# A change to a kernel

A Trainium2 kernel in raw Bass. Each change is traced through the code before it is run; then its result is given, and at the end why.

## The inputs

From the reference program:

~~~python
D_MODEL = 1024
BATCH = 1
SEQ = 1024
DEPTH = 1
D_MIX = D_MODEL
LRU_WIDTH = D_MIX // 2
LRU_BLOCKS = 8
LRU_BLOCK = LRU_WIDTH // LRU_BLOCKS
CONV_WIDTH = 4
LRU_C = 8.0
ATT_HEAD_DIM = 64
ATT_WIDTH = D_MIX - LRU_WIDTH
ATT_HEADS = ATT_WIDTH // (2 * ATT_HEAD_DIM)
ATT_V_DIM = 2 * ATT_HEAD_DIM
Q_BLOCK = 128
ROPE_THETA = 10000.0
D_FF = 4 * D_MODEL
NORM_EPS = 1e-6
IN_COLS = 2 * LRU_WIDTH + 3 * ATT_WIDTH
kernel_name = "hymba_style_rglru_diffattn_layer"
_drawn_inputs = setup_inputs
def setup_inputs(seed: int = 0) -> dict:
    key = jax.random.key(seed)
    ks = jax.random.split(key, 24)
    f32 = jnp.float32
    L = DEPTH
    def nrm(k, shape, scale):
        return jax.random.normal(k, shape, f32) * scale
    def gain(k, n):
        return 1.0 + 0.02 * jax.random.normal(k, (L, n), f32)
    u = jax.random.uniform(ks[10], (L, LRU_WIDTH), f32, 0.9, 0.999)
    a0 = u ** (1.0 / LRU_C)
    lru_lambda = jnp.log(a0) - jnp.log1p(-a0)
    return {
        "x": jax.random.normal(ks[0], (BATCH, SEQ, D_MODEL), f32),
        "norm_mix_pre": gain(ks[1], D_MODEL),
        "w_in": nrm(ks[2], (L, D_MODEL, IN_COLS), D_MODEL ** -0.5),
        "conv_w": nrm(ks[3], (L, CONV_WIDTH, LRU_WIDTH), CONV_WIDTH ** -0.5),
        "conv_b": nrm(ks[4], (L, LRU_WIDTH), 0.01),
        "w_gate_a": nrm(ks[5], (L, LRU_BLOCKS, LRU_BLOCK, LRU_BLOCK), LRU_BLOCK ** -0.5),
        "b_gate_a": nrm(ks[6], (L, LRU_WIDTH), 0.01),
        "w_gate_x": nrm(ks[7], (L, LRU_BLOCKS, LRU_BLOCK, LRU_BLOCK), LRU_BLOCK ** -0.5),
        "b_gate_x": nrm(ks[8], (L, LRU_WIDTH), 0.01),
        "lru_lambda": lru_lambda,
        "lambda_q1": nrm(ks[11], (L, ATT_HEAD_DIM), 0.1),
        "lambda_k1": nrm(ks[12], (L, ATT_HEAD_DIM), 0.1),
        "lambda_q2": nrm(ks[13], (L, ATT_HEAD_DIM), 0.1),
        "lambda_k2": nrm(ks[14], (L, ATT_HEAD_DIM), 0.1),
        "att_head_norm": gain(ks[15], ATT_V_DIM),
        "w_out": nrm(ks[16], (L, D_MIX, D_MODEL), D_MIX ** -0.5),
        "norm_mix_post": gain(ks[17], D_MODEL),
        "norm_mlp_pre": gain(ks[18], D_MODEL),
        "w_up": nrm(ks[19], (L, D_MODEL, D_FF), D_MODEL ** -0.5),
        "w_down": nrm(ks[20], (L, D_FF, D_MODEL), D_FF ** -0.5),
        "norm_mlp_post": gain(ks[21], D_MODEL),
    }
def setup_inputs(seed=0):
    import zlib
    import numpy as np
    out = dict(_drawn_inputs(seed))
    spreads = {}
    factors = {'b_gate_a': 64.0,
     'b_gate_x': 64.0,
     'att_head_norm': 4.179,
     'norm_mix_post': 10.267,
     'norm_mlp_pre': 40.568,
     'norm_mlp_post': 54.55,
     'conv_b': 5.164}
    for name, (base, spread) in spreads.items():
        noise = np.random.default_rng([zlib.crc32(name.encode()), seed]).standard_normal(out[name].shape)
        drawn = base * np.exp(spread * noise) if base else spread * noise
        out[name] = __import__('jax').numpy.asarray(drawn.astype(out[name].dtype))
    for name, factor in factors.items():
        out[name] = (out[name] * factor).astype(out[name].dtype)
    return out
~~~

## The kernel

This version passes the check below. Parts that the changes do not touch are left out, as marked.

~~~python
import math
from contextlib import ExitStack
import numpy as np
import concourse.bass as bass
from concourse import mybir
F32 = mybir.dt.float32
F32R = mybir.dt.float32r
ACT = mybir.ActivationFunctionType
ALU = mybir.AluOpType
AX = mybir.AxisListType
P = 128
D = 1024
T = 1024
KC = D // P
TT = T // P
HALF = 512
# ... lines 17 to 31 left out
N_OUT = 16
P_VA = N_LRU
P_VB = P_VA + N_V
P_QK = P_VB + N_V
P_OUT = P_QK + N_QK
# ... lines 37 to 43 stand in the diff
A11, S2, S1, S3, A12, S4, A22 = range(7)
C_GPRE, C_GMLP = 0, KC
C_CONVW = 2 * KC
C_CONVB = C_CONVW + TAPS * LC
C_BA = C_CONVB + LC
# ... lines 49 to 52 left out
def build(nc, x, weights, gate_weights, columns, lam_rows, post_gains, rope, constants, out):
    with ExitStack() as ctx:
        ctx.enter_context(nc.allow_non_contiguous_dma(reason="small parameters"))
        base = (nc.sbuf_base + 63) // 64 * 64
        KB = 1024
        at_x = base
        at_y = at_x + 64 * KB
        at_v = at_y + 64 * KB
        at_w = at_v + 32 * KB
        at_s = at_w + 24 * KB
        at_c = at_s + 20 * KB
        def sb(name, shape, dt, offset):
            return nc.alloc_sbuf_tensor_at(name, shape, dt, offset=offset)
        xh = sb("xh", [P, KC, T], F32R, at_x)
        xl = sb("xl", [P, KC, T], F32R, at_x + 32 * KB)
        yacc = [sb("yacc0", [P, 4, D], F32, at_x + 16 * KB), sb("yacc1", [P, 4, D], F32, at_x + 48 * KB)]
        x_b = sb("x_b", [P, KC, T], F32, at_x)
        yh = sb("yh", [P, KC, T], F32R, at_y)
# ... lines 71 to 82 left out
        raw = [sb(f"raw{s}", [P, D], F32, at_w + 4 * s * KB) for s in range(2)]
        wh = [sb(f"wh{s}", [P, D], F32R, at_w + (8 + 4 * s) * KB) for s in range(2)]
        wl = [sb(f"wl{s}", [P, D], F32R, at_w + (16 + 4 * s) * KB) for s in range(2)]
# ... lines 86 to 92 left out
        gwl = sb("gwl", [P, 2, P], F32R, at_s + 17 * KB)
        cos_t = sb("cos_t", [P, 2, T], F32, at_s)
        q_sb = sb("q_sb", [P, 2, T], F32, at_s + 8 * KB)
        q_rot = sb("q_rot", [P, T], F32, at_s + 16 * KB)
        wt = [sb("wt0", [P, TT - 2, 2 * P], F32, at_v + 16 * KB), sb("wt1", [P, TT, 2 * P], F32, at_v + 22 * KB)]
        o_sq = sb("o_sq", [P, 2, 2 * P], F32, at_v + 30 * KB)
        diag = [sb("diag01", [P, 2, T], F32, at_x + 40 * KB), sb("diag23", [P, 2, T], F32, at_s)]
        g_post = sb("g_post", [P, D], F32, at_s)
        junk = sb("junk", [P, 2, D], F32, at_s + 8 * KB)
# ... lines 102 to 120 stand in the diff
        end_l = sb("end_l", [P, 2, T], F32R, at_y + 40 * KB)
        g_out = sb("g_out", [P, D], F32, at_y + 48 * KB)
        out_junk = sb("out_junk", [P, D], F32, at_y + 52 * KB)
        small_at = [at_c]
        def small(name, shape, dt=F32):
# ... lines 126 to 140 left out
        mean_sq = small("mean_sq", [P, 5, TT])
        var = small("var", [P, TT])
        root = small("root", [P, TT])
# ... lines 144 to 161 left out
        def bank(b):
            return pair[b // 2][:, HALF * (b % 2):HALF * (b % 2) + HALF]
# ... lines 164 to 170 left out
        def sem(name):
            return ctx.enter_context(nc.semaphore(name))
# ... lines 173 to 177 left out
        raw_loaded = [sem(f"raw_loaded{s}") for s in range(2)]
        w_hi = sem("w_hi")
        w_lo = sem("w_lo")
# ... lines 181 to 265 left out
        t_hi = sem("t_hi")
        t_lo = sem("t_lo")
        s_made = sem("s_made")
        block_hi = sem("block_hi")
# ... lines 270 to 275 stand in the diff
        relu_done = sem("relu_done")
        act_hi = sem("act_hi")
        relu_sq = sem("relu_sq")
        act_lo = sem("act_lo")
        down_done = sem("down_done")
        y_added = sem("y_added")
        fin_sq = sem("fin_sq")
        fin_var = sem("fin_var")
        fin_root = sem("fin_root")
        g_out_loaded = sem("g_out_loaded")
        fin_gained = sem("fin_gained")
        fin_done = sem("fin_done")
        fin_half = sem("fin_half")
        half_done = sem("half_done")
        half_added = sem("half_added")
        stored = sem("stored")
        block = ctx.enter_context(nc.Block())
        def mm3(pe, o, a_hi, a_lo, b_hi, b_lo, first, last):
            pe.matmul(o, a_hi, b_hi, start=first, stop=False)
            pe.matmul(o, a_hi, b_lo, start=False, stop=False)
# ... lines 296 to 301 stand in the diff
        head_sums = bank(6)[:, 2 * P:2 * P + TT * HEADS]
        lru_mix = [22, 24, 26, 28]
        head_mix = [29, 31]
        EARLY_NORM = 2 * TT
# ... lines 306 to 313 left out
        MERGED = GROUPS - 2
# ... lines 315 to 331 left out
        def late_out(j):
            if j < 2:
                return xl[:, 4 * j:4 * j + 2, 0:HALF], xl[:, 4 * j + 2:4 * j + 4, 0:HALF]
            return yh[:, 4 * j - 8:4 * j - 6, HALF:T], yh[:, 4 * j - 6:4 * j - 4, HALF:T]
        late = [(0, 1), (2,), (3,)]
# ... lines 337 to 347 stand in the diff
        def _(sp):
            for t in range(TT):
                if t == TT // 2 - 1:
# ... lines 351 to 360 stand in the diff
            t = TT - 1
            sp.wait_ge(fin_done, TT)
            sp.dma_start(out[0, P * t:P * t + P, 0:HALF], h_sb[:, t, 0:HALF]).then_inc(stored, 16)
            sp.wait_ge(fin_half, 1)
            sp.dma_start(out[0, P * t:P * t + P, HALF:D], h_sb[:, t, HALF:D]).then_inc(stored, 16)
            sp.wait_ge(stored, 16 * (TT + 1))
        @block.gpsimd
        def _(pool):
# ... lines 369 to 420 left out
        def _(pe):
# ... lines 422 to 425 left out
            def feature_bank(slot, o, rh, rl, hf, split_from=None):
                tok = slice(HALF * hf, HALF * hf + HALF)
# ... lines 428 to 436 left out
            def token_piece(slot, j, tiles, bank0, bank_read=None, chunk=lambda k: k, parts=range(2)):
                for kk in parts:
                    k = 2 * j + kk
                    w_cols = slice(HALF * kk, HALF * kk + HALF)
                    for n, t in enumerate(tiles):
                        tok = slice(P * t, P * t + P)
# ... lines 443 to 457 left out
            def gate_products(c):
                pe.wait_ge(xc_lo, c + 1)
                for g in range(2):
                    for hf in range(2):
                        tok = slice(HALF * hf, HALF * hf + HALF)
# ... lines 463 to 513 left out
            def project(n):
                for c in range(chunks_done[0], chunks_done[0] + n):
# ... lines 516 to 526 left out
                    tok = slice(HALF * hf, HALF * hf + HALF)
# ... lines 528 to 604 left out
            def out_part(j, tiles):
                pe.wait_ge(w_lo, P_OUT + j + 1)
                pe.wait_ge(lru_mixed, LC)
                for kk in range(2):
                    k = 2 * j + kk
                    w_cols = slice(HALF * kk, HALF * kk + HALF)
                    for t in tiles:
                        if k == 0:
                            pe.wait_ge(exped, 2 * (steps - 1) + t // 2 + 1)
                        tok = slice(P * t, P * t + P)
# ... lines 615 to 676 left out
            def late_tiles(tiles, order):
                for j in order:
                    w_h, w_l = late_out(j)
                    pe.wait_ge(w_lo, P_UP - 4 + j + 1)
                    for n in tiles:
                        tok = slice(P * (4 + n), P * (4 + n) + P)
# ... lines 683 to 690 left out
            for j in range(2, 4):
                pe.wait_ge(w_lo, P_OUT + j + 1)
# ... lines 693 to 698 left out
            for quarter in range(1, 3):
                for j in range(4):
                    pe.wait_ge(w_lo, P_OUT + 4 * quarter + j + 1)
# ... lines 702 to 707 left out
            first_half_transposes(range(4, KC))
            def up(g2):
                for cc in range(2):
                    pe.wait_ge(w_lo, 2 * g2 + (P_UP - 2) + cc + 1)
# ... lines 712 to 734 stand in the diff
                    pe.wait_ge(bank_taken, taken(i))
                product_part(bank(0), A11, yh[:, k1, b1], yl[:, k1, b1], i, True, True).then_inc(product, 1)
                product_part(bank(3), S2, t_h[1], t_l[1], i, True, True).then_inc(product, 1)
                product_part(bank(1), S1, t_h[0], t_l[0], i, True, True).then_inc(product, 1)
# ... lines 739 to 758 stand in the diff
                    if t >= 2 or not (isinstance(g, int) and g == 0):
                        pe.wait_ge(y_added, 8 * g + t - 1)
                    tok = slice(P * t, P * t + P)
                    for hf in range(2):
                        o = pair[2 + t % 2][:, HALF * hf:HALF * hf + HALF]
                        d = slice(HALF * hf, HALF * hf + HALF)
                        for cc in range(2):
                            mm = mm3(pe, o, xh[:, cc, tok], xl[:, cc, tok], wdh[:, cc, d], wdl[:, cc, d], cc == 0,
                                     cc == 1)
                    mm.then_inc(down_done, 1)
            def last_part(t, hf, n):
                tok = slice(P * t, P * t + P)
                d = slice(HALF * hf, HALF * hf + HALF)
                for cc in range(2):
                    w_hi_part, w_lo_part = (wh[cc], wl[cc]) if n else (wdh[:, cc, :], wdl[:, cc, :])
                    a_hi, a_lo = (end_h, end_l) if n else (xh, xl)
                    mm = mm3(pe, pair[last_pair(t)][:, d], a_hi[:, cc, tok], a_lo[:, cc, tok], w_hi_part[:, d],
                             w_lo_part[:, d], n == 0 and cc == 0, n == 1 and cc == 1)
# ... lines 777 to 783 stand in the diff
                    else:
                        pe.wait_ge(bank_taken, taken(GROUPS - FIRST_W))
# ... lines 786 to 792 stand in the diff
                    mm.then_inc(down_done, 1)
                for t in range(4, TT):
                    pe.wait_ge(y_added, 8 * MERGED + t - 3)
                    for hf in range(2):
# ... lines 797 to 800 left out
                    mm.then_inc(down_done, 1)
            for cc in range(2):
                pe.wait_ge(w_lo, P_UP + cc + 1)
                feature_bank(cc, bank(2 * cc), yh, yl, 0, 16).then_inc(up_done, 1)
                late_transposes(2 * cc)
            for cc in range(2):
                feature_bank(cc, bank(2 * cc + 1), yh, yl, 1, 32).then_inc(up_done, 1)
# ... lines 808 to 821 stand in the diff
        def _(act):
            def hi(p, dst, slot_wait=None):
                s = slot_wait[2]
                act.wait_ge(raw_loaded[s], slot_wait[3])
                if slot_wait[0] is not None:
                    act.wait_ge(slot_wait[0], slot_wait[1])
                act.activation(dst, raw[s][:, :], ACT.Copy).then_inc(w_hi, 1)
# ... lines 829 to 838 left out
            def x_square(t):
# ... lines 840 to 842 left out
                act.activation(u_t[:, t % 2, :], x_sb[:, t, :], ACT.Square,
                               accum_out=mean_sq[:, 0, t:t + 1]).then_inc(squares, 1)
# ... lines 845 to 859 left out
            act.activation(root[:, :], var[:, :], ACT.Sqrt).then_inc(root_ready, 1)
# ... lines 861 to 951 left out
            def exp_step(s):
                i = s % TT
                for m in range(2):
# ... lines 955 to 957 left out
                    act.activation(probs[:, s % 2, m, 0:P * (i + 1)], score_bank(s, m)[:, 0:P * (i + 1)], ACT.Exp,
                                   bias=negmax[:, s % 2, m:m + 1],
                                   accum_out=sum1[:, s % 2:s % 2 + 1] if m else sum0[:, s:s + 1]
# ... lines 961 to 1018 left out
            def y_squares(quarter, tiles=range(4)):
                for n in tiles:
# ... lines 1021 to 1026 left out
                    act.activation(relu[:, done % 2, :], o, ACT.Square,
                                   accum_out=mean_sq[:, 4 if quarter % 2 else 1, t:t + 1]).then_inc(y_squared, 1)
            def h_square(n):
# ... lines 1030 to 1032 left out
                act.activation(junk[:, n % 2, :], h_sb[:, n, :], ACT.Square,
                               accum_out=mean_sq[:, 2, n:n + 1]).then_inc(h_squared, 1)
# ... lines 1035 to 1094 left out
            def act_unit(g, par, cc, hf):
                first = isinstance(g, int) and g == 0
                n, slot = (2 * hf + cc, cc) if first else (4 * g + 2 * cc + hf, hf)
                act.wait_ge(up_done, n + 1)
                if not (first and hf == 0):
                    act.wait_ge(act_lo, n - 1)
                act.activation(relu[:, slot, :], bank(2 * cc + hf), ACT.Relu).then_inc(relu_done, 1)
                act.wait_ge(relu_done, n + 1)
                act.activation(xh[:, 2 * par + cc, HALF * hf:HALF * hf + HALF], relu[:, slot, :],
                               ACT.Square).then_inc(act_hi, 1)
            def t_highs(first, last):
                for n in range(first, last):
# ... lines 1107 to 1126 stand in the diff
            def act_high(dst, hf):
                for cc in range(2):
                    act.activation(dst[:, cc, HALF * hf:HALF * hf + HALF], quad[2 * cc + hf][:, :],
                                   ACT.Copy).then_inc(act_hi, 1)
            def act_highs(g, copies=False):
                for hf in range(2):
                    if copies:
                        first_sums(4 * hf)
# ... lines 1135 to 1142 stand in the diff
                    act.activation(yacc[t // 4][:, t % 4, :], pair[2 + t % 2][:, :], ACT.Copy).then_inc(y_added, 1)
            def relus(g):
                for n in range(4):
                    act.wait_ge(up_done, 4 * g + n + 1)
                    if g > 1:
# ... lines 1148 to 1153 left out
            for cc in range(2):
                act_unit(0, 0, cc, 1)
                hi(None, wh[cc][:, :], (up_done, 3 + cc, cc, 16 * (P_UP // 2 + 2)))
            act.wait_ge(h_squared, TT)
            for cc in range(2):
                hi(None, wdh[:, cc, :], (None, None, cc, 16 * (P_UP // 2 + 3)))
            t_highs(0, 3)
            relus(1)
# ... lines 1162 to 1199 stand in the diff
            def link(ins):
                chain[0] += 1
                ins.then_inc(dve_chain, 1)
                dve.wait_ge(dve_chain, chain[0])
            def lo(dst, src_hi, s, n):
                dve.wait_ge(w_hi, n)
                dve.tensor_tensor(dst, raw[s][:, :], src_hi.bitcast(F32), ALU.subtract).then_inc(w_lo, 1)
            def lo_early(p):
                lo(wl[p % 2][:, :], wh[p % 2][:, :], p % 2, p + 1)
            def rsqrt_pre(sums, v, n, signal):
                dve.tensor_scalar(v, sums, 1.0 / n, EPS, ALU.mult, ALU.add).then_inc(signal, 1)
# ... lines 1211 to 1217 left out
            def split_lo(n, dst_h, dst_l, gain0, b):
# ... lines 1219 to 1221 left out
                dve.scalar_tensor_tensor(dst_l[:, k, cols_], bank(b), cols[:, gain0 + k:gain0 + k + 1],
                                         dst_h[:, k, cols_].bitcast(F32), ALU.mult,
                                         ALU.subtract).then_inc(tr_lo, 1)
# ... lines 1225 to 1236 left out
            for n, t in enumerate((6, 7)):
                dve.wait_ge(x_loaded[t], 16)
                dve.tensor_tensor_reduce(out=u_t[:, 2 + n, :], in0=x_sb[:, t, :], in1=x_sb[:, t, :], scale=1.0,
                                         scalar=0.0, op0=ALU.mult, op1=ALU.add,
                                         accum_out=mean_sq[:, 0, t:t + 1]).then_inc(squares_v, 1)
# ... lines 1242 to 1466 left out
            def late_lo(j):
                p = P_UP - 4 + j
                w_h, w_l = late_out(j)
# ... lines 1470 to 1484 left out
            first = slice(0, 4)
# ... lines 1486 to 1529 left out
            def act_unit(g, par, cc, hf):
                first = isinstance(g, int) and g == 0
# ... lines 1532 to 1536 left out
                tok = slice(HALF * hf, HALF * hf + HALF)
                dve.tensor_tensor(xl[:, 2 * par + cc, tok], relu[:, slot, :], xh[:, 2 * par + cc, tok].bitcast(F32),
                                  ALU.subtract).then_inc(act_lo, 1)
            def sum_step(g, t):
                dve.wait_ge(down_done, 8 * g + t + 1)
                if isinstance(g, int) and g == 1 and t == 0:
                    dve.wait_ge(y_added, TT)
                y = yacc[t // 4][:, t % 4, :]
                dve.tensor_tensor(y, y, pair[2 + t % 2][:, :], ALU.add).then_inc(y_added, 1)
# ... lines 1546 to 1576 stand in the diff
                dve.wait_ge(product, 8 * i + 3)
                dve.wait_ge(bank_taken, taken(i) + 1)
                dve.tensor_tensor(u5[:, :], u2[:, :], bank(1), ALU.add).then_inc(bank_taken, 1)
                dve.wait_ge(product, 8 * i + 4)
# ... lines 1581 to 1588 stand in the diff
                dve.wait_ge(product, 8 * i + 6)
                dve.tensor_tensor(quad[1][:, :], u5[:, :], bank(1), ALU.add).then_inc(bank_taken, 1)
                square(1, i)
                dve.wait_ge(product, 8 * i + 7)
                dve.tensor_tensor(quad[2][:, :], quad[2][:, :], bank(2), ALU.add).then_inc(bank_taken, 1)
                square(2, i)
                dve.wait_ge(product, 8 * i + 8)
                dve.tensor_tensor(quad[3][:, :], quad[3][:, :], bank(3), ALU.add).then_inc(bank_taken, 1)
                square(3, i)
            def act_lows(dst_h, dst_l, g, hf):
                for cc in range(2):
                    tok = slice(HALF * hf, HALF * hf + HALF)
                    dve.wait_ge(act_hi, 4 * g + 2 * hf + cc + 1)
                    dve.tensor_tensor(dst_l[:, cc, tok], quad[2 * cc + hf][:, :], dst_h[:, cc, tok].bitcast(F32),
                                      ALU.subtract).then_inc(act_lo, 1)
            def down_window(i):
# ... lines 1605 to 1628 stand in the diff
            def input_blocks():
                f = (yh, yl)
                b1, b2, k1, k2 = slice(0, HALF), slice(HALF, T), slice(0, J), slice(J, 2 * J)
                def y(n, k, b):
# ... lines 1633 to 1635 left out
                link(dve.tensor_tensor(t_f[0], y(0, k1, b2), y(1, k1, b2), ALU.add))
                link(dve.tensor_tensor(t_f[0], t_f[0], y(0, k1, b1), ALU.subtract))
                dve.tensor_tensor(t_f[0], t_f[0], y(1, k1, b1), ALU.subtract).then_inc(t_raw, 1)
                link(dve.tensor_tensor(t_f[2], y(0, k2, b2), y(1, k2, b2), ALU.add))
                dve.wait_ge(t_raw, 1)
                dve.tensor_tensor(t_f[1], t_f[2], t_f[0], ALU.subtract).then_inc(t_raw, 1)
                link(dve.tensor_tensor(t_f[2], t_f[2], y(0, k1, b2), ALU.subtract))
                dve.tensor_tensor(t_f[2], t_f[2], y(1, k1, b2), ALU.subtract).then_inc(t_raw, 1)
                t_split(0, 1)
                t_split(2, 3)
            def last_input_block():
                k2, b1 = slice(J, 2 * J), slice(0, HALF)
                dve.wait_ge(up_done, 4 * FIRST_W)
                link(dve.tensor_tensor(t_f[3], yh[:, k2, b1].bitcast(F32), yl[:, k2, b1].bitcast(F32), ALU.add))
                dve.wait_ge(t_raw, 2)
                dve.tensor_tensor(t_f[3], t_f[3], t_f[1], ALU.subtract).then_inc(t_raw, 1)
# ... lines 1652 to 1659 left out
            for cc in range(2):
                act_unit(0, 0, cc, 1)
                lo(wl[cc][:, :], wh[cc][:, :], cc, P_UP + 2 + cc + 1)
            down_lo(0, True)
            input_blocks()
            squares_of(1)
            for cc in range(2):
                lo(wl[cc][:, :], wh[cc][:, :], cc, P_UP + 6 + cc + 1)
            for hf in range(2):
# ... lines 1669 to 1685 stand in the diff
                dve.wait_ge(down_done, 8 * MERGED + t + 1)
                dve.tensor_tensor(y, y, pair[last_pair(t)][:, :], ALU.add).then_inc(y_added, 1)
            def last_half_sum(hf):
                t = TT - 1
                y = yacc[t // 4][:, t % 4, HALF * hf:HALF * hf + HALF]
                o = pair[last_pair(t)][:, HALF * hf:HALF * hf + HALF]
                if hf == 0:
                    dve.wait_ge(half_done, 1)
                    dve.tensor_tensor(y, y, o, ALU.add).then_inc(half_added, 1)
                else:
                    dve.wait_ge(down_done, 8 * MERGED + t + 1)
                    dve.tensor_tensor(y, y, o, ALU.add).then_inc(y_added, 1)
# ... lines 1698 to 1728 stand in the diff
    r = D // n_cols
    w = w.reshape(-1, r, P, w.shape[1] // n_cols, n_cols)
    return w.transpose(3, 0, 2, 1, 4).reshape(-1, P, D)
def column_pieces(w):
    return w.reshape(KC, P, -1, P).transpose(2, 1, 0, 3).reshape(-1, P, D)
def lay_out_weights(w_in, w_out, w_up, w_down):
# ... lines 1735 to 1739 left out
    down = w_down.reshape(GROUPS, 2, P, D)
# ... lines 1741 to 1790 left out
~~~

## The check

Each version is built for the chip and then run in the instruction-level simulator with its race detector on. The run must end, and the outputs must be finite and agree with the reference within bounds. A version can fail by a data race, a semaphore race, a deadlock, NaN or inf, wrong values, a read of memory that it has not written, or a refusal by the build. The simulator fills memory that was never written with NaN and refuses most reads of bytes that still belong to an earlier tile. The race detector takes semaphore waits and drains, with what follows from them, as order. Queue order serves between TensorE's matmuls and transposes, except in the row-tile case below; on another engine it does not order a compute instruction's write after an earlier compute instruction's read, whatever the distance. It also counts as data races, when nothing orders them, two engines on one PSUM bank and 32-partition quadrant, reads included; two matmuls from different row tiles of one tiling mode into one bank and quadrant; and two Pool instructions in which different Q7 cores both read or both write the same 16 partitions, the cores being counted from each operand's start partition. A wait on an engine's compute instruction covers its earlier compute instructions. Most reads of SBUF or PSUM bytes last written under another tensor's name are refused, padding included.

## Change 1, to the kernel above

~~~diff
--- before.py
+++ after.py
@@ -37,7 +37,7 @@
 P_UP = P_OUT + N_OUT
 GROUPS = FF // (2 * P)
 PIECES = P_UP + 4 * GROUPS
-J = 2
+J = 3
 JC = J * P
 REST = KC - 2 * J
 FIRST_W = 3
@@ -102,19 +102,23 @@
         wdh = sb("wdh", [P, 2, D], F32R, at_s)
         wdl = sb("wdl", [P, 2, D], F32R, at_s + 8 * KB)
         relu = sb("relu", [P, 2, HALF], F32, at_s + 16 * KB)
-        wbh = sb("wbh", [P, 7, JC], F32R, at_w + 8 * KB)
-        wbl = sb("wbl", [P, 7, JC], F32R, at_w + 15 * KB)
-        woh = sb("woh", [P, 2, REST * P], F32R, at_x + 40 * KB)
-        wol = sb("wol", [P, 2, REST * P], F32R, at_x + 44 * KB)
-        s_raw = sb("s_raw", [P, 4, JC], F32, at_v + 24 * KB)
-        t_h = [sb(f"t{n + 1}h", [P, J, HALF], F32R, at_v + 8 * n * KB)[:, :, :] for n in range(3)]
-        t_l = [sb(f"t{n + 1}l", [P, J, HALF], F32R, at_v + (8 * n + 4) * KB)[:, :, :] for n in range(3)]
-        t_f = [sb(f"t{n + 1}f", [P, J, HALF], F32, at_v + (8 * n + 4) * KB)[:, :, :] for n in range(3)]
+        up_h = sb("up_h", [P, 2, D], F32R, at_w + 8 * KB)
+        up_l = sb("up_l", [P, 2, D], F32R, at_w)
+        s_h = {n: sb(f"s{n}h", [P, JC], F32R, at_w + 16 * KB + 1536 * m) for m, n in enumerate((S1, S2, S4))}
+        s_at = {S1: at_w + 16 * KB + 3 * 1536, S2: at_w + 16 * KB + 4 * 1536, S4: at_v + 30 * KB}
+        s_l = {n: sb(f"s{n}l", [P, JC], F32R, s_at[n]) for n in (S1, S2, S4)}
+        s_f = {n: sb(f"s{n}f", [P, JC], F32, s_at[n]) for n in (S1, S2, S4)}
+        wd_f = sb("wd_f", [P, 2, D], F32, at_s + 8 * KB)
+        wl_f = [sb(f"wl_f{cc}", [P, D], F32, at_w + (16 + 4 * cc) * KB) for cc in range(2)]
+        t_at = [(at_v, at_v + 6 * KB), (at_v + 12 * KB, at_v + 18 * KB), (at_v + 24 * KB, at_x + 40 * KB)]
+        t_h = [sb(f"t{n + 1}h", [P, J, HALF], F32R, a)[:, :, :] for n, (a, _) in enumerate(t_at)]
+        t_l = [sb(f"t{n + 1}l", [P, J, HALF], F32R, b)[:, :, :] for n, (_, b) in enumerate(t_at)]
+        t_f = [sb(f"t{n + 1}f", [P, J, HALF], F32, b)[:, :, :] for n, (_, b) in enumerate(t_at)]
         t_f.append(hm_a[:, 0:J, HALF:T])
         t_h.append(yh[:, 0:J, HALF:T])
         t_l.append(yl[:, 0:J, HALF:T])
         quad = [sb(f"quad{n}", [P, HALF], F32, at_x + (8 + 2 * n) * KB) for n in range(4)]
-        m1 = sb("m1", [P, HALF], F32, at_w + 22 * KB)
+        m1 = sb("m1", [P, HALF], F32, at_x + 46 * KB)
         u2 = sb("u2", [P, HALF], F32, at_s + 16 * KB)
         u5 = sb("u5", [P, HALF], F32, at_s + 18 * KB)
         end_h = sb("end_h", [P, 2, T], F32R, at_y + 32 * KB)
@@ -270,6 +274,11 @@
         block_lo = sem("block_lo")
         product = sem("product")
         m_copied = sem("m_copied")
+        up_loaded = sem("up_loaded")
+        down_loaded = sem("down_loaded")
+        end_loaded = sem("end_loaded")
+        down_hi = sem("down_hi")
+        down_lo_done = sem("down_lo_done")
         bank_taken = sem("bank_taken")
         squared = sem("squared")
         up_done = sem("up_done")
@@ -296,6 +305,7 @@
             return pe.matmul(o, a_lo, b_hi, start=False, stop=last)
         def groups_upto(s):
             return sum(n % TT // 4 + 1 for n in range(s + 1))
+        last_norms = [(0, 1), (2, 3), (4,), (5,), (6,), (7,)]
         def last_pair(t):
             return (2 + t) % 4
         w_banks = (7, 5)
@@ -337,11 +347,19 @@
         hm_banks = (0, 1, 2, 3, 1, 3, 4, 5)
         def pieces_of(t):
             return t[:, :].rearrange("p (k c) -> p k c", c=P)
-        def flat(ap):
-            return ap.rearrange("p a b -> p (a b)")
-        def block_source(n):
-            return {A11: raw[0][:, 0:JC], A12: raw[0][:, JC:2 * JC], A22: raw[1][:, JC:2 * JC], S1: s_raw[:, 0, :],
-                    S2: s_raw[:, 1, :], S3: s_raw[:, 2, :], S4: s_raw[:, 3, :]}[n]
+        piece_blocks = {A11: (0, 0), A12: (0, JC), S3: (1, 0), A22: (1, JC)}
+        def block_of(n, pieces, sums):
+            if n in piece_blocks:
+                cc, c = piece_blocks[n]
+                return pieces[cc][:, c:c + JC]
+            return sums[n][:, :]
+        def rest_of(cc, pieces):
+            return pieces[cc][:, 2 * JC:D]
+        up_hs = [up_h[:, cc, :] for cc in range(2)]
+        up_ls = [up_l[:, cc, :] for cc in range(2)]
+        up_fs = [raw[cc][:, :] for cc in range(2)]
+        N_RAW = P_UP + 4 * FIRST_W - 2
+        LAST_W = GROUPS - FIRST_W - 1
         def taken(i):
             return 8 * i
         @block.sync
@@ -351,10 +369,30 @@
                     sp.dma_start(raw[0][:, :], weights[0]).then_inc(raw_loaded[0], 16)
                 sp.dma_start(x_sb[:, t, :], x[0, P * t:P * t + P, :]).then_inc(x_loaded[t], 16)
             sp.dma_start(raw[1][:, :], weights[1]).then_inc(raw_loaded[1], 16)
-            with sp.Fori(0, PIECES // 2 - 1) as i:
+            with sp.Fori(0, N_RAW // 2 - 1) as i:
                 for s in range(2):
                     sp.wait_ge(w_lo, 2 * i + s + 1)
                     sp.dma_start(raw[s][:, :], weights[2 * i + s + 2]).then_inc(raw_loaded[s], 16)
+            sp.wait_ge(w_lo, N_RAW)
+            def load_up(i):
+                if isinstance(i, int) and i == 0:
+                    sp.wait_ge(up_done, 4 * FIRST_W)
+                else:
+                    sp.wait_ge(product, 8 * i)
+                for cc in range(2):
+                    sp.dma_start(raw[cc][:, :], weights[4 * i + (P_UP + 4 * FIRST_W - 2) + cc]).then_inc(up_loaded, 16)
+            def load_down(i):
+                sp.wait_ge(down_done, 8 * i + 8 * (FIRST_W - 1))
+                for cc in range(2):
+                    sp.dma_start(wd_f[:, cc, :], weights[4 * i + P_UP + 4 * FIRST_W + cc]).then_inc(down_loaded, 16)
+            load_up(0)
+            load_down(0)
+            with sp.Fori(1, LAST_W + 1) as i:
+                load_up(i)
+                load_down(i)
+            sp.wait_ge(product, 8 * LAST_W + 8)
+            for cc in range(2):
+                sp.dma_start(wl_f[cc][:, :], weights[PIECES - 2 + cc]).then_inc(end_loaded, 16)
             for t in range(TT - 1):
                 sp.wait_ge(fin_done, t + 1)
                 sp.dma_start(out[0, P * t:P * t + P, :], h_sb[:, t, :]).then_inc(stored, 16)
@@ -712,23 +750,24 @@
                     for mm in feature_piece(cc, pair[cc], yh, yl):
                         mm.then_inc(up_done, 1)
             def product_part(o, n, b_h, b_l, i, first, last):
-                pe.wait_ge(block_lo, 7 * i + n + 1)
+                pe.wait_ge(block_lo, 9 * i + n + 1)
+                w_h, w_l = block_of(n, up_hs, s_h), block_of(n, up_ls, s_l)
                 for k in range(J):
                     w = slice(P * k, P * k + P)
-                    mm = mm3(pe, o, wbh[:, n, w], wbl[:, n, w], b_h[:, k, :], b_l[:, k, :], first and k == 0,
+                    mm = mm3(pe, o, w_h[:, w], w_l[:, w], b_h[:, k, :], b_l[:, k, :], first and k == 0,
                              last and k == J - 1)
                 return mm
-            def rest_part(cc, hf, g, first):
-                pe.wait_ge(w_lo, 4 * g + P_UP - 2 + cc + 1)
+            def rest_part(cc, hf, i, first):
+                pe.wait_ge(block_lo, 9 * i + 8 + cc)
+                w_h, w_l = rest_of(cc, up_hs), rest_of(cc, up_ls)
                 tok = slice(HALF * hf, HALF * hf + HALF)
                 for k in range(REST):
                     w = slice(P * k, P * k + P)
-                    mm = mm3(pe, bank(2 * cc + hf), woh[:, cc, w], wol[:, cc, w], yh[:, 2 * J + k, tok],
+                    mm = mm3(pe, bank(2 * cc + hf), w_h[:, w], w_l[:, w], yh[:, 2 * J + k, tok],
                              yl[:, 2 * J + k, tok], first and k == 0, k == REST - 1)
                 return mm
             def up_winograd(i):
                 k1, k2, b1, b2 = slice(0, J), slice(J, 2 * J), slice(0, HALF), slice(HALF, T)
-                g = i + FIRST_W
                 if isinstance(i, int) and i == 0:
                     pe.wait_ge(relu_done, 4 * FIRST_W)
                 else:
@@ -739,20 +778,23 @@
                 product_part(bank(2), S3, t_h[2], t_l[2], i, True, True).then_inc(product, 1)
                 pe.wait_ge(m_copied, i + 1)
                 product_part(bank(0), A12, yh[:, k2, b1], yl[:, k2, b1], i, True, False)
-                rest_part(0, 0, g, False).then_inc(product, 1)
+                rest_part(0, 0, i, False).then_inc(product, 1)
                 pe.wait_ge(bank_taken, taken(i) + 2)
                 product_part(bank(1), S4, yh[:, k2, b2], yl[:, k2, b2], i, True, False)
-                rest_part(0, 1, g, False).then_inc(product, 1)
+                rest_part(0, 1, i, False).then_inc(product, 1)
                 pe.wait_ge(bank_taken, taken(i) + 4)
                 product_part(bank(2), A22, t_h[3], t_l[3], i, True, False)
-                rest_part(1, 0, g, False).then_inc(product, 1)
+                rest_part(1, 0, i, False).then_inc(product, 1)
                 pe.wait_ge(bank_taken, taken(i) + 1)
-                rest_part(1, 1, g, True).then_inc(product, 1)
+                rest_part(1, 1, i, True).then_inc(product, 1)
             def up_waits(g2):
                 pe.wait_ge(relu_done, 2 * g2)
-            def down(g, wait_piece):
+            def down(g):
                 pe.wait_ge(act_lo, 4 * g + 2)
-                pe.wait_ge(w_lo, wait_piece)
+                if isinstance(g, int) and g < FIRST_W - 1:
+                    pe.wait_ge(w_lo, 4 * g + P_UP + 6)
+                else:
+                    pe.wait_ge(down_lo_done, 2 * g - 2 * (FIRST_W - 2))
                 for t in range(TT):
                     if t == TT // 2:
                         pe.wait_ge(act_lo, 4 * g + 4)
@@ -777,7 +819,7 @@
                 return mm
             def down_last():
                 pe.wait_ge(act_lo, 4 * MERGED + 4)
-                pe.wait_ge(w_lo, PIECES - 2)
+                pe.wait_ge(down_lo_done, 2 * LAST_W + 2)
                 for t in range(4):
                     if t < 2:
                         pe.wait_ge(y_added, 8 * MERGED + t - 1)
@@ -786,7 +828,7 @@
                     for hf in range(2):
                         last_part(t, hf, 0)
                 pe.wait_ge(act_lo, 4 * GROUPS)
-                pe.wait_ge(w_lo, PIECES)
+                pe.wait_ge(down_lo_done, 2 * LAST_W + 4)
                 for t in range(4):
                     for hf in range(2):
                         mm = last_part(t, hf, 1)
@@ -808,14 +850,14 @@
             for g in range(1, FIRST_W):
                 up_waits(2 * g)
                 up(2 * g)
-                down(g - 1, 4 * g + P_UP + 2)
+                down(g - 1)
             pe.wait_ge(t_lo, 4)
             up_winograd(0)
-            down(FIRST_W - 1, 4 * FIRST_W + P_UP + 2)
+            down(FIRST_W - 1)
             with pe.Fori(1, MERGED - FIRST_W + 1) as i:
                 up_winograd(i)
                 g = i + (FIRST_W - 1)
-                down(g, 4 * g + P_UP + 6)
+                down(g)
             up_winograd(MERGED - FIRST_W + 1)
             down_last()
         @block.scalar
@@ -1107,20 +1149,19 @@
                     act.wait_ge(t_raw, n + 1)
                     act.activation(t_h[n], t_f[n], ACT.Copy).then_inc(t_hi, 1)
             def block_his(i):
-                if isinstance(i, int) and i == 0:
-                    act.wait_ge(up_done, 4 * FIRST_W)
-                else:
-                    act.wait_ge(product, 8 * i)
-                for cc in range(2):
-                    act.wait_ge(raw_loaded[cc], 32 * i + 16 * (P_UP // 2 + 2 * FIRST_W))
+                act.wait_ge(up_loaded, 32 * i + 32)
                 for n in range(7):
-                    if n == S2:
+                    if n in (S2, S1, S3):
                         act.wait_ge(s_made, 4 * i + 3)
                     elif n == S4:
                         act.wait_ge(s_made, 4 * i + 4)
-                    act.activation(wbh[:, n, :], block_source(n), ACT.Copy).then_inc(block_hi, 1)
+                    act.activation(block_of(n, up_hs, s_h), block_of(n, up_fs, s_f), ACT.Copy).then_inc(block_hi, 1)
                 for cc in range(2):
-                    act.activation(woh[:, cc, :], raw[cc][:, 2 * JC:D], ACT.Copy).then_inc(w_hi, 1)
+                    act.activation(rest_of(cc, up_hs), rest_of(cc, up_fs), ACT.Copy).then_inc(block_hi, 1)
+            def down_his(i):
+                act.wait_ge(down_loaded, 32 * i + 32)
+                for cc in range(2):
+                    act.activation(wdh[:, cc, :], wd_f[:, cc, :], ACT.Copy).then_inc(down_hi, 1)
             def m1_copy(i):
                 act.wait_ge(product, 8 * i + 1)
                 act.activation(m1[:, :], bank(0), ACT.Copy).then_inc(m_copied, 1)
@@ -1135,8 +1176,6 @@
                     act.wait_ge(squared, 4 * g - 1 + hf)
                     act.wait_ge(down_done, 8 * g - 4 + 4 * hf)
                     act_high(xh, hf)
-                for cc in range(2):
-                    hi(None, wdh[:, cc, :], (None, None, cc, 32 * g + 16 * (P_UP // 2 + 3)))
             def first_sums(first):
                 for t in range(first, first + 4):
                     act.wait_ge(down_done, t + 1)
@@ -1162,38 +1201,43 @@
             for cc in range(2):
                 hi(None, wh[cc][:, :], (None, None, cc, 32 + 16 * (P_UP // 2 + 2)))
             act_highs(1, True)
+            for cc in range(2):
+                hi(None, wdh[:, cc, :], (None, None, cc, 32 + 16 * (P_UP // 2 + 3)))
             relus(2)
             block_his(0)
             t_highs(3, 4)
             act_highs(2)
             with act.Fori(1, GROUPS - FIRST_W) as i:
                 m1_copy(i - 1)
+                down_his(i - 1)
                 block_his(i)
                 act_highs(i + (FIRST_W - 1))
-            i = MERGED - FIRST_W + 1
-            m1_copy(i)
-            act.wait_ge(product, 8 * i + 8)
+            m1_copy(LAST_W)
+            down_his(LAST_W)
+            act.wait_ge(product, 8 * LAST_W + 8)
             act.wait_ge(squared, 4 * (GROUPS - 1))
             for hf in range(2):
                 act_high(end_h, hf)
+            act.wait_ge(end_loaded, 32)
             for cc in range(2):
-                hi(None, wh[cc][:, :], (None, None, cc, 16 * (PIECES // 2)))
-            act.wait_ge(w_lo, PIECES)
-            for t in range(TT):
-                y = yacc[t // 4][:, t % 4, :]
-                if t >= 1:
-                    act.wait_ge(fin_sq, t)
-                if t == TT - 1:
-                    act.wait_ge(half_added, 1)
-                    act.activation(out_junk[:, 0:HALF], y[:, 0:HALF], ACT.Square, accum_out=mean_sq[:, 4, t:t + 1])
-                    act.wait_ge(y_added, 8 * MERGED + t + 1)
-                    act.activation(out_junk[:, HALF:D], y[:, HALF:D], ACT.Square,
-                                   accum_out=mean_sq[:, 3, t:t + 1]).then_inc(fin_sq, 1)
-                else:
-                    act.wait_ge(y_added, 8 * MERGED + t + 1)
-                    act.activation(out_junk[:, :], y, ACT.Square, accum_out=mean_sq[:, 3, t:t + 1]).then_inc(fin_sq, 1)
-                act.wait_ge(fin_var, t + 1)
-                act.activation(root[:, t:t + 1], var[:, t:t + 1], ACT.Sqrt).then_inc(fin_root, 1)
+                act.activation(wh[cc][:, :], wl_f[cc][:, :], ACT.Copy).then_inc(down_hi, 1)
+            for n, pair_ in enumerate(last_norms):
+                for t in pair_:
+                    y = yacc[t // 4][:, t % 4, :]
+                    if t >= 1:
+                        act.wait_ge(fin_sq, t)
+                    if t == TT - 1:
+                        act.wait_ge(half_added, 1)
+                        act.activation(out_junk[:, 0:HALF], y[:, 0:HALF], ACT.Square, accum_out=mean_sq[:, 4, t:t + 1])
+                        act.wait_ge(y_added, 8 * MERGED + t + 1)
+                        act.activation(out_junk[:, HALF:D], y[:, HALF:D], ACT.Square,
+                                       accum_out=mean_sq[:, 3, t:t + 1]).then_inc(fin_sq, 1)
+                    else:
+                        act.wait_ge(y_added, 8 * MERGED + t + 1)
+                        act.activation(out_junk[:, :], y, ACT.Square, accum_out=mean_sq[:, 3, t:t + 1]).then_inc(fin_sq, 1)
+                ts = slice(pair_[0], pair_[-1] + 1)
+                act.wait_ge(fin_var, n + 1)
+                act.activation(root[:, ts], var[:, ts], ACT.Sqrt).then_inc(fin_root, 1)
         @block.vector
         def _(dve):
             chain = [0]
@@ -1546,31 +1590,36 @@
             def down_lo(g, up_next):
                 for cc in range(2):
                     lo(wdl[:, cc, :], wdh[:, cc, :], cc, 4 * g + P_UP + (4 if up_next else 2) + cc + 1)
-            def s_blocks(i):
-                for cc in range(2):
-                    dve.wait_ge(raw_loaded[cc], 32 * i + 16 * (P_UP // 2 + 2 * FIRST_W))
+            def s_blocks(i, first):
+                dve.wait_ge(up_loaded, 32 * i + 32)
                 a11, a12 = raw[0][:, 0:JC], raw[0][:, JC:2 * JC]
                 a21, a22 = raw[1][:, 0:JC], raw[1][:, JC:2 * JC]
-                dve.tensor_tensor(s_raw[:, 0, :], a21, a22, ALU.add).then_inc(s_made, 1)
-                dve.tensor_tensor(s_raw[:, 2, :], a11, a21, ALU.subtract).then_inc(s_made, 1)
-                dve.wait_ge(s_made, 4 * i + 1)
-                dve.tensor_tensor(s_raw[:, 1, :], s_raw[:, 0, :], a11, ALU.subtract).then_inc(s_made, 1)
-                dve.wait_ge(s_made, 4 * i + 3)
-                dve.tensor_tensor(s_raw[:, 3, :], a12, s_raw[:, 1, :], ALU.subtract).then_inc(s_made, 1)
+                if first:
+                    dve.tensor_tensor(s_f[S1][:, :], a21, a22, ALU.add).then_inc(s_made, 1)
+                    dve.tensor_tensor(a21, a11, a21, ALU.subtract).then_inc(s_made, 1)
+                else:
+                    dve.wait_ge(s_made, 4 * i + 1)
+                    dve.tensor_tensor(s_f[S2][:, :], s_f[S1][:, :], a11, ALU.subtract).then_inc(s_made, 1)
+                    dve.wait_ge(s_made, 4 * i + 3)
+                    dve.tensor_tensor(s_f[S4][:, :], a12, s_f[S2][:, :], ALU.subtract).then_inc(s_made, 1)
             def block_los(i, blocks):
                 for n in blocks:
-                    dve.wait_ge(block_hi, 7 * i + n + 1)
-                    dve.tensor_tensor(wbl[:, n, :], block_source(n), wbh[:, n, :].bitcast(F32),
-                                      ALU.subtract).then_inc(block_lo, 1)
+                    dve.wait_ge(block_hi, 9 * i + n + 1)
+                    dve.tensor_tensor(block_of(n, up_ls, s_l), block_of(n, up_fs, s_f),
+                                      block_of(n, up_hs, s_h).bitcast(F32), ALU.subtract).then_inc(block_lo, 1)
             def rest_lo(i, cc):
-                dve.wait_ge(w_hi, 4 * i + 4 * FIRST_W + P_UP - 2 + cc + 1)
-                dve.tensor_tensor(wol[:, cc, :], raw[cc][:, 2 * JC:D], woh[:, cc, :].bitcast(F32),
-                                  ALU.subtract).then_inc(w_lo, 1)
+                dve.wait_ge(block_hi, 9 * i + 8 + cc)
+                dve.tensor_tensor(rest_of(cc, up_ls), rest_of(cc, up_fs), rest_of(cc, up_hs).bitcast(F32),
+                                  ALU.subtract).then_inc(block_lo, 1)
+            def down_los(i, cc):
+                dve.wait_ge(down_hi, 2 * i + cc + 1)
+                dve.tensor_tensor(wdl[:, cc, :], wd_f[:, cc, :], wdh[:, cc, :].bitcast(F32),
+                                  ALU.subtract).then_inc(down_lo_done, 1)
             def square(n, i):
                 dve.wait_ge(bank_taken, taken(i) + 5 + n)
                 dve.scalar_tensor_tensor(quad[n][:, :], quad[n][:, :], 0.0, quad[n][:, :], ALU.max,
                                          ALU.mult).then_inc(squared, 1)
-            def recombine(i, s_next):
+            def recombine(i):
                 dve.wait_ge(product, 8 * i + 2)
                 dve.wait_ge(m_copied, i + 1)
                 dve.tensor_tensor(u2[:, :], m1[:, :], bank(3), ALU.add).then_inc(bank_taken, 1)
@@ -1581,8 +1630,8 @@
                 dve.tensor_tensor(quad[2][:, :], u2[:, :], bank(2), ALU.add).then_inc(bank_taken, 1)
                 dve.wait_ge(bank_taken, taken(i) + 2)
                 dve.tensor_tensor(quad[3][:, :], u5[:, :], bank(2), ALU.add).then_inc(bank_taken, 1)
-                if s_next:
-                    s_blocks(i + 1)
+                for cc in range(2):
+                    down_los(i, cc)
                 dve.wait_ge(product, 8 * i + 5)
                 dve.tensor_tensor(quad[0][:, :], m1[:, :], bank(0), ALU.add).then_inc(bank_taken, 1)
                 square(0, i)
@@ -1605,24 +1654,26 @@
                 g = i + (FIRST_W - 1)
                 for t in range(TT):
                     sum_step(g - 1, t)
-                    if t == 0:
-                        block_los(i, (A11, S2, S1))
-                    elif t == 1:
-                        block_los(i, (S3, A12, S4))
+                    if t == 1:
+                        s_blocks(i, True)
                     elif t == 2:
+                        s_blocks(i, False)
+                    elif t == 3:
+                        block_los(i, (A11, S2))
+                    elif t == 4:
+                        block_los(i, (S1, S3))
+                    elif t == 5:
+                        block_los(i, (A12, S4))
+                    elif t == 6:
                         block_los(i, (A22,))
                         rest_lo(i, 0)
-                    elif t == 3:
+                    elif t == 7:
                         rest_lo(i, 1)
-                    elif t == 4:
-                        act_lows(xh, xl, g, 0)
-                    if isinstance(i, int) and i == 0:
-                        if t == 5:
-                            t_split(1, 2)
-                        elif t == 6:
-                            t_split(3, 4)
-                act_lows(xh, xl, g, 1)
-                down_lo(g, True)
+                if isinstance(i, int) and i == 0:
+                    t_split(1, 2)
+                    t_split(3, 4)
+                for hf in range(2):
+                    act_lows(xh, xl, g, hf)
             def t_split(n, highs):
                 dve.wait_ge(t_hi, highs)
                 dve.tensor_tensor(t_l[n], t_f[n], t_h[n].bitcast(F32), ALU.subtract).then_inc(t_lo, 1)
@@ -1669,17 +1720,18 @@
                 act_lows(xh, xl, 1, hf)
             down_lo(1, True)
             squares_of(2)
-            s_blocks(0)
             last_input_block()
             down_window(0)
-            with dve.Fori(1, GROUPS - FIRST_W) as i:
-                recombine(i - 1, True)
+            with dve.Fori(1, LAST_W + 1) as i:
+                recombine(i - 1)
                 down_window(i)
-            recombine(MERGED - FIRST_W + 1, False)
+            recombine(LAST_W)
             for hf in range(2):
                 act_lows(end_h, end_l, GROUPS - 1, hf)
             for cc in range(2):
-                lo(wl[cc][:, :], wh[cc][:, :], cc, PIECES - 1 + cc)
+                dve.wait_ge(down_hi, 2 * LAST_W + 2 + cc + 1)
+                dve.tensor_tensor(wl[cc][:, :], wl_f[cc][:, :], wh[cc][:, :].bitcast(F32),
+                                  ALU.subtract).then_inc(down_lo_done, 1)
             dve.wait_ge(g_out_loaded, 16)
             def last_sum(t):
                 y = yacc[t // 4][:, t % 4, :]
@@ -1698,31 +1750,33 @@
             def last_gain(t):
                 dve.wait_ge(y_added, 8 * MERGED + t + 1)
                 dve.tensor_tensor(y_gain[:, t, :], yacc[t // 4][:, t % 4, :], g_out[:, :], ALU.mult).then_inc(fin_gained, 1)
-            def last_norm(t):
-                ts = slice(t, t + 1)
-                dve.wait_ge(fin_sq, t + 1)
-                if t == TT - 1:
+            def last_norm(n):
+                ts = slice(last_norms[n][0], last_norms[n][-1] + 1)
+                dve.wait_ge(fin_sq, last_norms[n][-1] + 1)
+                if last_norms[n][-1] == TT - 1:
                     link(dve.tensor_tensor(mean_sq[:, 3, ts], mean_sq[:, 3, ts], mean_sq[:, 4, ts], ALU.add))
                 rsqrt_pre(mean_sq[:, 3, ts], var[:, ts], D, fin_var)
-                dve.wait_ge(fin_root, t + 1)
+                dve.wait_ge(fin_root, n + 1)
                 rsqrt_post(var[:, ts], root[:, ts], t1[:, ts], t2[:, ts], rstd[:, 3, ts])
             def last_residual(t, cols_, signal):
                 dve.wait_ge(fin_gained, t + 1)
                 dve.wait_ge(h_back[t], 16)
                 dve.scalar_tensor_tensor(h_sb[:, t, cols_], y_gain[:, t, cols_], rstd[:, 3, t:t + 1],
                                          h_sb[:, t, cols_], ALU.mult, ALU.add).then_inc(signal, 1)
-            for t in range(TT - 1):
-                last_sum(t)
-                last_gain(t)
-                if t == TT - 2:
-                    last_half_sum(0)
-                last_norm(t)
-                last_residual(t, slice(0, D), fin_done)
+            for n in range(len(last_norms) - 1):
+                for t in last_norms[n]:
+                    last_sum(t)
+                    last_gain(t)
+                    if t == TT - 2:
+                        last_half_sum(0)
+                last_norm(n)
+                for t in last_norms[n]:
+                    last_residual(t, slice(0, D), fin_done)
             t = TT - 1
             last_half_sum(1)
             dve.wait_ge(half_added, 1)
             last_gain(t)
-            last_norm(t)
+            last_norm(len(last_norms) - 1)
             last_residual(t, slice(0, HALF), fin_done)
             last_residual(t, slice(HALF, D), fin_half)
 def row_pieces(w, n_cols):
~~~

### Trace

1. The hunks, in order.
- `J = 3`: JC = 384, REST = 2; the T and S block shapes grow.
- Buffers: `up_h` over wh, `up_l` over raw, `s_h`/`s_l`/`s_f`, `wd_f` over wdl, `wl_f` over wl; T blocks and m1 move.
- New semaphores up_loaded, down_loaded, end_loaded, down_hi, down_lo_done; `last_norms`; `block_of`, `rest_of`, N_RAW, LAST_W.
- Sync: the raw loop stops at N_RAW, then load_up, load_down, last loads.
- PE: block_lo is counted by 9; down waits on down_lo_done.
- ACT: block_his, down_his, moved wdh copies, paired norms.
- DVE: s_blocks in two parts and partly in place, block_los in place, down_los in recombine, act_lows at the window's end, paired norms.

2. Bytes in at_w (24 KB). up_l takes 0-8 KB, up_h 8-16 KB. s_h starts at 16384 and takes 3 x 1536 = 4608. s_l of S1 takes 4608-6144 of that area and S2 6144-7680, ending at 24064 of 24576. They fit.

3. Bytes elsewhere. T1 takes v+0-12 KB, T2 v+12-24, t3h v+24-30, and S4's low part v+30-31.5 of 32. t3l takes x+40-46 and m1 x+46-48; yacc1 begins at x+48. PE's down products read only xl chunks 0 and 1, x+32-40. quad stays at x+8-16. No live overlap shows. Whatever stood earlier in v+24-32 or x+40-46 has its last readers partly in left-out lines; the printed waits on up_done 3 and 4 put PE's out projection before the T blocks.

4. Is the piece order kept? Past P_UP the pieces are up0 0-1, up1 2-3, down0 4-5, up2 6-7, down1 8-9, up3 10-11, down2 12-13. N_RAW = P_UP + 10 stops after down1. load_up(0) takes P_UP + 10, load_down(0) P_UP + 12. With GROUPS 16, LAST_W = 12: load_up(12) takes 58-59 (up15), load_down(12) 60-61 (down14), and the last loads 62-63. Every piece is loaded once.

5. Does the hand-over from raw hold? ACT's moved wdh copy waits raw_loaded 16*(P_UP//2 + 5), which matches piece P_UP + 8. `down_lo(1, True)` reaches w_lo P_UP + 10, which is N_RAW and also what down(1) awaits through `4 * g + P_UP + 6`. load_up(0) then waits up_done 12, so wh and wl are free for up_h and the sums. ACT gets that order through up_loaded. Closed.

6. Can load_down overwrite wdl early? It waits down_done 8i + 16: 16 for i=0, after down(1); for i=12, 112, after down(13), and down(14) needs that load. down_his waits for it, so wdh is free too. down(2) needs down_lo_done 2, down(13) needs 24, down_last 26 and 28; down_los gives 2i + 2 and the final pair 28. Both DMAs of a pair are waited for at the full 32, and the next pair depends on work behind that wait, so no increment mixes.

7. Does a cycle arise at trip 0? ACT block_his(0) stops at s_made 3, which DVE gives after `sum_step(1, 2)`, needing down_done 11. PE's down(1) needs act_lo 8 and w_lo P_UP + 10, both earlier on DVE, and y_added, whose first 8 counts ACT gives earlier in `first_sums` and whose count 9 DVE gives in `sum_step(1, 0)`. DVE then gets block_hi 1-9, ACT proceeds to t_highs(3, 4), DVE finishes t_split(1, 2) and (3, 4), and t_lo 4 releases up_winograd(0). act_highs(2) needs down_done 16, already given. At trip 1 ACT does m1_copy(0), down_his(0), and DVE's down_los(0) sits in recombine(0). block_his(1) then needs sums of down(2), which needs act_lo 10 and down_lo_done 2, both there. Trip 12 has the same shape. No cycle.

8. block_lo order: the window emits A11, S2, S1, S3, A12, S4, A22, rest0, rest1, which are 9i + 1 to 9i + 9. PE waits `9 * i + n + 1` and `9 * i + 8 + cc`. They match.

9. Values at J = 3. Blocks are raw columns 0:384 and 384:768, rest 768:1024 = 2 x 128, with yh chunks 6 and 7. S3 = a11 - a21 is written over a21 and read as block (1, 0). S1 = a21 + a22 is issued first, S2 = S1 - a11, S4 = a12 - S2. Nothing later needs the old a21. The algebra is the former one. t_f[3] takes chunks 0-2 of hm_a, whose declaration is left out.

10. Names. PE reads up_l, written in all six blocks and both rests by block_los and rest_lo; S1, S2 and S4 are read from s_l, written too. wdl and wl are rewritten under their own names from wd_f and wl_f. The next DMA writes raw, wd_f or wl_f before a read under that name.

11. Is the in-place write a race? `s_f[S1] = a21 + a22` reads a21 and the next DVE instruction writes a21 with no wait. Queue order on DVE does not order a write after an earlier read, so this is a suspicion to measure. The kernel that passes has the same form in input_blocks: `dve.tensor_tensor(t_f[1], t_f[2], t_f[0], ...)` reads t_f[2], and the next line `link(dve.tensor_tensor(t_f[2], t_f[2], ...` reads and writes it, its wait coming only afterwards. There too the writer itself reads the bytes. On the chip the Trainium skill describes a next op of VectorE that starts once the pipe is empty, but warns that this is no visibility fence and that an op not held starts earlier; that does not settle the detector.

12. The other in-place writes. block_los(S2) at t=3 writes bytes that the S4 sum read at t=2; block_hi 9i + 2 rests on s_made 3 only. sum_step 3 proves, through PE's `8 * g + t - 1`, only sum 1. So this is again a write after an earlier DVE read, by an instruction that reads the same bytes. A11 is covered by the wait on s_made 4i + 3; a12 at t=5 by down_done, since PE's tile 5 follows sum 3, which follows the S4 sum. Every ACT read that `block_los` and `rest_lo` write over is covered by block_hi.

13. Are the end copies ordered? wl_f is loaded after product 8*12 + 8, when s_h and s_l are dead. ACT writes end_h and wh after that same product count. out_junk lies over yl, last read by those products, so dropping `wait_ge(w_lo, PIECES)` uncovers nothing printed.

14. Paired norms. n=0: DVE sums 0 and 1, ACT gives fin_sq 2, then fin_var 1 and fin_root 1. `last_norms[4]` is (6,), where the half sum of tile 7 is taken; the last norm is n=5 and waits fin_root 6. fin_done still rises once per tile. PE's waits on y_added do not depend on the norms.

15. Weighing. Counts, pieces, bytes and cycles close. The riskiest new access is the in-place write of a21, with block_los(S2) beside it; under the strict reading it is a write after an unwaited read. The printed passing line `link(dve.tensor_tensor(t_f[2], t_f[2], ...` has that very form and is accepted, which is what closes it, though less firmly than a wait would. The remaining doubt is in left-out owners of v+24-32 and x+40-46. The forecast is a pass, with a data race as the alternative.

Verdict before the run: it passes the check (chance of passing: 68 in 100).

### Result

The version passed the check. It also gave the right result on a Trainium2 chip.

## Why change 1 passed

A near version failed with a semaphore race:

~~~text
SemaphoreRace: SP (I-247) increments semaphore 216:down_loaded from 416 to 432 and is not ordered after Activation (I-5065)'s wait for it >= 416, which can be met by SP (I-236) (incremented it to 400), SP (I-243) (incremented it to 416) and also by SP (I-243) (incremented it to 416) and this update: on hardware the wait may pass after either.
~~~

From that version to this one:

~~~diff
--- before.py
+++ after.py
@@ -277,4 +277,5 @@
         up_loaded = sem("up_loaded")
         down_loaded = sem("down_loaded")
+        end_loaded = sem("end_loaded")
         down_hi = sem("down_hi")
         down_lo_done = sem("down_lo_done")
@@ -392,5 +393,5 @@
             sp.wait_ge(product, 8 * LAST_W + 8)
             for cc in range(2):
-                sp.dma_start(wl_f[cc][:, :], weights[PIECES - 2 + cc]).then_inc(down_loaded, 16)
+                sp.dma_start(wl_f[cc][:, :], weights[PIECES - 2 + cc]).then_inc(end_loaded, 16)
             for t in range(TT - 1):
                 sp.wait_ge(fin_done, t + 1)
@@ -1218,5 +1219,5 @@
             for hf in range(2):
                 act_high(end_h, hf)
-            act.wait_ge(down_loaded, 32 * LAST_W + 64)
+            act.wait_ge(end_loaded, 32)
             for cc in range(2):
                 act.activation(wh[cc][:, :], wl_f[cc][:, :], ACT.Copy).then_inc(down_hi, 1)
~~~

The pass needs every wait on a load count to be reachable by only one set of increments. The tight place is the tail. With `LAST_W` 12, `down_his(LAST_W)` waits `down_loaded` for 32*12 + 32 = 416, while SP issues the `wl_f` loads after `sp.wait_ge(product, 8 * LAST_W + 8)`, 104.

Product 104 proves nothing about that wait. ACT signals through `m1_copy(LAST_W)` before `down_his(LAST_W)`, and PE's last products need at most `bank_taken` `taken(i) + 4`, which DVE gives before `down_los`.

The near version put those loads on `down_loaded`: I-247 raises it from 416 to 432, ordered after neither ACT's wait for 416 nor the increments which that wait counts. The Trainium skill's DMA page says in-flight DMAs sharing a semaphore can fill each other's count, so 416 might be seen before the down pieces land. The message gives the race; harm on a chip was not run.

`then_inc(end_loaded, 16)` with `act.wait_ge(end_loaded, 32)` removes it.

Inside the loop sharing is safe: `load_down(i + 1)` waits `down_done` 8i + 24, so `down(i + 2)` is finished; it needed `down_lo_done` 2i + 2, behind `down_his(i)`. `load_up(i)` waits product 8i, which needs `block_lo` 9i, behind the previous `up_loaded` waits.

The trace in hindsight. The forecast was right. Steps 4, 6, 7 and 8 decided it; their piece numbers and counts recompute. Step 6 closed the semaphores for repeated pairs, but no step asked why the last pair needs `end_loaded`; step 13 treated only its bytes. Step 10 is false: "up_l, written in all six blocks and both rests"; it holds four blocks, A11, A12, S3 and A22, plus two rests. Step 14 is false where it says that PE's waits on y_added do not depend on the norms: at t = 6 `down_last` waits `8 * MERGED + t - 3`, the count that `last_sum(2)` gives, and DVE issues that sum only after `last_norm(0)`. No cycle follows, because the squares and roots that this norm waits for rest only on the first two sums. Steps 11 and 12 found unwaited DVE writes over bytes read earlier and leaned on a passing line of the same form; the run shows the detector accepts them here, without showing why. Steps 3, 9 and 13 rested on left-out declarations or readers (`hm_a`, `yl`, the owners of v+24-32); the pass settles those for the simulator, and the chip run gave the right result.

To carry over. When loads move to new semaphores, check the final load after a loop too: unless its issue is ordered after the consumer's last wait for the loop's own loads, or after the increments which that wait counts, or that wait counts the final load in full as well, it needs a semaphore of its own.
